# A change to a kernel

A Trainium2 kernel in Tile. Each change is traced through the code before it is run; then its result is given, and at the end why.

## The inputs

From the reference program:

~~~python
D_MODEL = 1024
BATCH = 1
SEQ = 256
DEPTH = 2
HEAD_DIM = 64
MIX_WIDTH = D_MODEL
N_MIXERS = 4
GROUP_WIDTH = MIX_WIDTH // N_MIXERS
DIL_HEADS = GROUP_WIDTH // HEAD_DIM
DIL_PATTERNS = ((128, 1), (512, 4), (2048, 16))
DIL_MAX_WIN = 2048
Q_BLOCK = 128
NSA_HEADS = GROUP_WIDTH // HEAD_DIM
NSA_CMP_LEN = 32
NSA_CMP_STRIDE = 16
NSA_CMP_HIDDEN = 256
NSA_SEL_LEN = 64
NSA_TOPN = 16
NSA_WIN = 512
NSA_BRANCHES = 3
FORCE_BONUS = 1.0e4
GLA_HEADS = 4
GLA_DV = GROUP_WIDTH // GLA_HEADS
GLA_DK = GLA_DV // 2
GLA_RANK = 16
GLA_TAU = 16.0
GLA_CHUNK = 16
S5_GROUP = 16
S5_GROUPS = GROUP_WIDTH // S5_GROUP
S5_STATE = 64
D_FF = 2752
N_EXPERTS = 8
TOP_K = 2
D_FF_EXPERT = 3584
N_SOFTMAX_HEADS = DIL_HEADS + NSA_HEADS
EPS = 1e-6
NEG_INF = -1e30
PROJ_WIDTH = sum(w for _, w in PROJ_LAYOUT)
kernel_name = "hybrid_parallel_mixer_block"
~~~

The reference program's inputs, by name, type and shape:

~~~text
x: float32 [1, 256, 1024]
norm1_g: float32 [2, 1024]
w_in: float32 [2, 1024, 2460]
dil_qk_g: float32 [2, 2, 64]
nsa_qk_g: float32 [2, 4, 64]
nsa_cmp_pos: float32 [2, 2, 32, 64]
nsa_cmp_w1: float32 [2, 2, 2048, 256]
nsa_cmp_w2: float32 [2, 2, 256, 64]
gla_wa2: float32 [2, 16, 128]
gla_ba: float32 [2, 128]
gla_norm_g: float32 [2, 64]
s5_a_re: float32 [2, 16, 64]
s5_a_im: float32 [2, 16, 64]
s5_b_re: float32 [2, 16, 64, 16]
s5_b_im: float32 [2, 16, 64, 16]
s5_c_re: float32 [2, 16, 16, 64]
s5_c_im: float32 [2, 16, 16, 64]
s5_d: float32 [2, 256]
s5_log_dt: float32 [2, 16]
s5_glu_w: float32 [2, 256, 256]
s5_glu_b: float32 [2, 256]
out_norm_g: float32 [2, 1024]
w_out: float32 [2, 1024, 1024]
norm2_g: float32 [2, 1024]
ffn_w_gate: float32 [1, 1024, 2752]
ffn_w_up: float32 [1, 1024, 2752]
ffn_w_down: float32 [1, 2752, 1024]
moe_router_w: float32 [1, 1024, 8]
moe_router_b: float32 [1, 8]
moe_w_gate: float32 [1, 8, 1024, 3584]
moe_w_up: float32 [1, 8, 1024, 3584]
moe_w_down: float32 [1, 8, 3584, 1024]
~~~

## The kernel

This version passes the check below. Parts that the changes do not touch are left out, as marked.

~~~python
import math
from contextlib import ExitStack
import numpy as np
import concourse.bass as bass
import concourse.tile as tile
from concourse import mybir
F32 = mybir.dt.float32
F32R = mybir.dt.float32r
I32 = mybir.dt.int32
AF = mybir.ActivationFunctionType
ALU = mybir.AluOpType
AX = mybir.AxisListType
E = mybir.EngineType
P = 128
# ... lines 15 to 20 left out
NE = 8
# ... lines 22 to 35 left out
TWO_PI = 2.0 * math.pi
PI_A = 6.28125
PI_B = 0.0019350051879882812
# ... lines 39 to 42 left out
PI_C = TWO_PI - PI_A - PI_B
# ... lines 44 to 57 left out
PARW = _o
CST = {}
_o = 0
for _n, _w in (("id", 128), ("o256", 128), ("b64", 128), ("sl", 32), ("hm", 4), ("h2", 2), ("du", 256)):
    CST[_n] = (_o, _w)
    _o += _w
CSTW = _o
# ... lines 65 to 70 stand in the diff
CA = {"bd": (0, 1024), "bn": (1024, 1024), "cb": (2048, 128), "cv": (2176, 128)}
CAW = 2304
def _constants():
    c = np.zeros((P, CSTW), np.float32)
    def put(n, v):
        o, w = CST[n]
        c[:, o:o + w] = np.asarray(v, np.float32).reshape(P, w)
# ... lines 78 to 82 left out
    put("sl", (p[:, None] % 32 == np.arange(32)[None, :] % 16) & (np.arange(32)[None, :] % 16 < 15)
# ... lines 84 to 113 left out
    mult = (d <= 128).astype(np.float64) + (d % 4 == 0) + (d % 16 == 0)
# ... lines 115 to 120 left out
    sl = (2.0 ** (-2.0 * np.arange(4) - 1))[None, None, :, None]
    dist = tt - (cc * 16 + 31)
    val = (dist >= 0) & (cc < 15) & (sl > 0)
    a[:, 0:1024] = bd.reshape(P, -1)
    a[:, 1024:2048] = bn.reshape(P, -1)
    a[:, 2048:2176] = np.where(val, -sl * dist, NEGB).reshape(P, -1)
    a[:, 2176:2304] = val.reshape(P, -1)
    return c, g, a, cm
def _layout(inp):
# ... lines 130 to 135 left out
    def put(n, l, v, rows=slice(None)):
# ... lines 137 to 140 left out
    for l in range(L):
# ... lines 142 to 157 left out
        put("wa2", l, f["gla_wa2"][l], slice(0, 16))
        put("wa2", l, f["gla_ba"][l][None], slice(64, 65))
# ... lines 160 to 181 left out
    def cols(l, *names):
        out = []
        for n in names:
            if isinstance(n, int):
                out.append(np.zeros((D, n), np.float32))
            else:
                o, w = OFF[n]
                out.append(f["w_in"][l][:, o:o + w])
# ... lines 190 to 213 left out
    for g in range(FFG):
        a, b = 256 * g, min(256 * g + 256, D_FF)
        for i, k in enumerate(("ffn_w_gate", "ffn_w_up")):
# ... lines 217 to 225 left out
    moe = np.empty((NE, 7, 6, P, 2048), np.float32)
    for i, k in enumerate(("moe_w_gate", "moe_w_up")):
        w = f[k][0].reshape(NE, 2, 4, P, 7, 512)
        moe[:, :, 2 * i:2 * i + 2] = w.transpose(0, 4, 1, 3, 2, 5).reshape(NE, 7, 2, P, 2048)
    w = f["moe_w_down"][0].reshape(NE, 7, 2, 2, P, D)
    moe[:, :, 4:6] = w.transpose(0, 1, 2, 4, 3, 5).reshape(NE, 7, 2, P, 2048)
# ... lines 232 to 235 left out
class Build:
# ... lines 237 to 244 left out
    def mm(self, out, lhsT, rhs, start, stop):
        self.nc.tensor.matmul(out, lhsT, rhs, start=start, stop=stop, skip_group_check=True)
    def weights(self, cx, name, ring, hl, keep=0):
        self.ring, self.nhl, self.iraw, self.ihl, self.keep = ring, hl, 0, 0, keep
        if ring.strip("w"):
            self.wx = cx.enter_context(self.tc.tile_pool(name=name, bufs=1, side="right", reuse_waits="tile"))
    def load(self, src, cuts=1, halves=2):
# ... lines 252 to 254 left out
        for c in range(cuts):
            s = slice(2048 // cuts * c, 2048 // cuts * (c + 1))
            s = slice(s.start, min(s.stop, 1024 * halves))
# ... lines 258 to 262 left out
    def split(self, raw, g=None, tail=None, start=1, key=None, place=None):
        out = []
        for j, r in enumerate(raw):
            eng = g[j] if type(g) is tuple else g
            if key is not None and LO[self.l][2 * key + j] == "g":
                eng = self.nc.gpsimd
            if place and j == 0:
                hi, lo = place
                r = r.rearrange("p (a b) -> p a b", a=8)
            else:
                i = self.ihl % (HL + self.nhl)
                self.ihl += 1
                pool, n = (self.wx, self.nhl) if i < self.nhl else (self.wp, HL)
                hi = pool.tile([P, 1024], F32R, name="whi", tag="whi", bufs=n)
                lo = pool.tile([P, 1024], F32R, name="wlo", tag="wlo", bufs=n)
            self.last_hi = self.nc.scalar.activation(hi, r, AF.Copy).ins
            def sub(lo=lo, r=r, hi=hi, eng=eng or self.nc.vector):
                self.last_lo = eng.tensor_sub(lo, r, hi.bitcast(F32)).ins
            if tail is not None and j >= start:
                tail.append(sub)
            else:
                sub()
            out.append((hi, lo))
        return out
# ... lines 287 to 294 left out
    def rsqrt(self, pool, out, in_, scale, tag):
        nc = self.nc
        nc.scalar.activation(out, in_, AF.Ln, bias=self.eps, scale=scale)
        nc.scalar.activation(out, out, AF.Exp, scale=-0.5)
    def run(self):
        tc, nc, a = self.tc, self.nc, self.a
        with ExitStack() as ctx:
# ... lines 302 to 304 left out
            self.id = cp.tile([P, P], F32, name="id")
# ... lines 306 to 309 left out
            with tc.tile_pool(name="tabp", bufs=1, reuse_waits="tile") as self.tabp:
                s5p = self.tabp.tile([P, 72], F32, name="s5p")
                nc.scalar.dma_start(s5p, a["s5p"])
                for T in range(2):
                    for h in range(2):
                        c = slice(512 * h, 512 * h + 512)
# ... lines 316 to 352 left out
    def reduce_(self, pool, x, n, inv, parts):
        g = self.nc.vector
        k, r, t = (pool.tile([P, n], F32, name=f"rd{i}", tag=f"rd{i}") for i in range(3))
        g.tensor_scalar(k, x, inv, MAGIC, op0=ALU.mult, op1=ALU.add)
        g.tensor_scalar(k, k, -MAGIC, None, op0=ALU.add)
# ... lines 358 to 362 left out
    def exp_acc(self, out, in_, pool, n, coef):
# ... lines 364 to 369 left out
        g.tensor_scalar(k, k, 127.0, 8388608.0, op0=ALU.add, op1=ALU.mult)
        g.tensor_copy(ti, k)
        g.tensor_mul(out, q[:, 0], ti.bitcast(F32))
    def s5_setup(self, s5p):
# ... lines 374 to 380 left out
        with tc.tile_pool(name="s5t", bufs=1, side="right") as sp:
# ... lines 382 to 392 left out
            _, r = self.reduce_(sp, th, n, 1.0 / TWO_PI, (PI_A, PI_B, PI_C))
# ... lines 394 to 398 left out
            g.tensor_scalar(c, c, 1.0, None, op0=ALU.add)
# ... lines 400 to 402 left out
            g.tensor_scalar(c, m1, -2.0, 1.0, op0=ALU.mult, op1=ALU.add)
# ... lines 404 to 406 left out
            g.tensor_scalar(m1, m1, -0.5, 1.5, op0=ALU.mult, op1=ALU.add)
# ... lines 408 to 411 left out
            g.tensor_scalar(k, k, -1.0, None, op0=ALU.add)
# ... lines 413 to 422 left out
    def s5_tables(self, l, pool):
# ... lines 424 to 443 left out
        for m in range(8):
            for i in range(6, 8):
# ... lines 446 to 448 left out
                nc.scalar.activation(t[:, :, :w], tab[:, :, m, 0:w], AF.Copy, scale=sn)
                v.scalar_tensor_tensor(tab[:, 0, m, w:2 * w], tab[:, 0, m, 0:w], cs, t[:, 1, :w],
                                       op0=ALU.mult, op1=ALU.subtract)
                v.scalar_tensor_tensor(tab[:, 1, m, w:2 * w], tab[:, 1, m, 0:w], cs, t[:, 0, :w],
                                       op0=ALU.mult, op1=ALU.add)
        return tab
    def norm_T(self, pool, gain, hi, lo, tags, first=None):
# ... lines 456 to 460 left out
        half = [slice(512 * h, 512 * h + 512) for h in range(2)]
        with self.tc.manual_schedule(engines={E.Activation, E.DVE}):
            self.norm_body(gain, hi, lo, tags, ss, eb, rs, xn, half, first)
    def norm_body(self, gain, hi, lo, tags, ss, eb, rs, xn, half, first):
        nc, v = self.nc, self.nc.vector
        if first:
            q = self.x[:, 1, half[0]]
            v.tensor_tensor_reduce(xn[:, 1, half[0]], q, q, 1.0, 0.0, op0=ALU.mult, op1=ALU.add, accum_out=ss[:, 1, 0:1])
        for T in range(2):
            c = slice(T, T + 1)
            for h in range(2):
                if not (first and T and h == 0):
                    nc.scalar.activation(xn[:, T, half[h]], self.x[:, T, half[h]], AF.Square,
                                         accum_out=ss[:, T, h:h + 1])
                if h == 0:
                    nc.scalar.activation(eb[:, c], ss[:, T, 0:1], AF.Identity, bias=self.eps, scale=1.0 / D)
            nc.scalar.activation(rs[:, c], ss[:, T, 1:2], AF.Ln, bias=eb[:, c], scale=1.0 / D)
            nc.scalar.activation(rs[:, c], rs[:, c], AF.Exp, scale=-0.5)
            for h in range(2):
                v.tensor_scalar(xn[:, T, half[h]], self.x[:, T, half[h]], rs[:, c], None, op0=ALU.mult)
        tail = []
        if first:
            self.pre = self.split(first, tail=tail, key=0)
        for kp in range(4):
# ... lines 485 to 488 left out
                    nc.tensor.transpose(ps[:, j, T, :], xn[:, T, k * P:(k + 1) * P], self.cst_("id"))
            blocks = [(2 * kp + j, ps[:, j].rearrange("p a b -> p (a b)")) for j in range(2)]
            for k, src in blocks:
                i1 = nc.scalar.activation(hi[:, k, :], src, AF.Copy, scale=gain[:, k:k + 1])
# ... lines 493 to 497 left out
        self.last = (i1.ins, self.last_lo if first else i2.ins)
    def after(self):
        cx = ExitStack()
# ... lines 501 to 505 left out
        for _ in range(n):
            self.mm(t, w, x, True, True)
    def layer(self, l):
        tc, nc, a = self.tc, self.nc, self.a
        with ExitStack() as lx:
            self.weights(lx, f"wl{l}", "w" * RAW, 0)
            hp = lx.enter_context(tc.tile_pool(name=f"hp{l}", bufs=2, reuse_waits="tile"))
# ... lines 513 to 519 left out
    def ps(self, tag, shape, name):
        return self.pp.tile(shape, F32, name=name, tag=tag, bufs=self.psb[tag])
    def groups_T(self, hT, groups, tail=False):
        hi, lo = hT
# ... lines 524 to 547 left out
    def mixers(self, l, hp, lp):
        tc, nc, a = self.tc, self.nc, self.a
        self.l = l
        hi = hp.tile([P, 8, S], F32R, name="hhi", tag="hT")
        lo = hp.tile([P, 8, S], F32R, name="hlo", tag="hT")
# ... lines 553 to 563 left out
        self.hT = (hi, lo)
        with ExitStack() as mx:
            ap, sp, gp = (mx.enter_context(tc.tile_pool(name=f"{n}{l}", bufs=1, reuse_waits="tile"))
# ... lines 567 to 587 left out
    def wout(self, l, m):
        ws = [c for c in ORDER[l] if c in "0123"]
        W = self.split(self.load(self.a["wout"][l, m]), key=10 + m)
        first, last = m == int(ws[0]), m == int(ws[-1])
        for T in range(2):
# ... lines 593 to 614 left out
    def p_kc(self):
# ... lines 616 to 624 left out
        pc = self.ps("a", [P, 2, S], "w_cmp")
# ... lines 626 to 668 left out
    def p_gv(self):
        nc, r, lp, win = self.nc, self.r, self.lp, self.a["win"][self.l]
        hi, lo = self.hT
# ... lines 672 to 685 left out
        for T in range(2):
            nc.scalar.activation(gv[:, T], pv[T], AF.Copy)
        yield
    def p_gr(self):
        nc, r, gp, win = self.nc, self.r, self.gp, self.a["win"][self.l]
        hi, lo = self.hT
# ... lines 692 to 709 left out
        for T in range(2):
            nc.scalar.activation(sq[:, T], y[:, T], AF.Square, accum_out=ss[:, T:T + 1])
        self.rsqrt(ap, rs, ss, 1.0 / S, "xr")
        for T in range(2):
# ... lines 714 to 717 left out
                nc.tensor.transpose(t[:, k, T], y[:, T, k * P:k * P + P], self.cst_("id"))
# ... lines 719 to 745 left out
        nc.scalar.activation(out, out, AF.Exp, scale=-1.0)
# ... lines 747 to 830 left out
    def m_gla(self):
# ... lines 832 to 844 left out
        for T in range(2):
# ... lines 846 to 857 left out
        for T in range(2):
# ... lines 859 to 862 left out
        for T in range(2):
            g.tensor_mul(ST[:, T], idb, ds[:, T, :, None].to_broadcast([P, 4, P]))
        yield
        for lp in range(4):
# ... lines 867 to 871 left out
            nc.scalar.activation(E, L.rearrange("p a b c -> p a (b c)"), AF.Exp, scale=1.0 / 16)
            K = gp.tile([P, 2, S], F32, name="gK")
            v.tensor_mul(K, E, gk[:, None, :].to_broadcast([P, 2, S]))
            for j in range(2):
# ... lines 876 to 894 left out
                else:
                    self.mm(sc.rearrange("p (h t) -> p h t", h=4), K[:, j, 0:P], Q, True, True)
                    nc.scalar.activation(SX, sc.rearrange("p (h t) -> p h t", h=4), AF.Copy)
# ... lines 898 to 905 left out
        for h in range(4):
            hh = slice(64 * h, 64 * h + 64)
            self.mm(op[:, h], ST[:, 0, h], gv[:, 0, hh], True, True)
            self.mm(op[:, 4 + h], ST[:, 1, h], gv[:, 1, hh], True, False)
            self.mm(op[:, 4 + h], SX[:, h], gv[:, 0, hh], False, True)
# ... lines 911 to 913 left out
        v.tensor_reduce(ss, sq, axis=AX.X, op=ALU.add)
# ... lines 915 to 934 left out
    def softmax_seg(self, out, ps, bias, nm, den):
        nc = self.nc
        nc.vector.tensor_tensor_reduce(out, ps, bias, -0.125, 3.0e38, op0=ALU.add, op1=ALU.min, accum_out=nm)
        nc.scalar.activation(out, out, AF.Exp, bias=nm, scale=-1.0, accum_out=den)
    def m_dil(self):
# ... lines 940 to 969 left out
        pt = ap.tile([P, 4, P], F32, name="pt", bufs=2)
        nc.scalar.activation(pt, t, AF.Copy)
        for h in range(4):
            c = slice(256 + 64 * h, 256 + 64 * h + 64)
            self.mm(op[:, h], pt[:, h], gv[:, 0, c], True, True)
        yield
        for tl in range(2):
# ... lines 977 to 985 left out
            pt = ap.tile([P, 2, 2, P], F32, name="pt", bufs=2)
            nc.scalar.activation(pt, t, AF.Copy)
            for pr in range(2):
                h = 2 * tl + pr
                c = slice(256 + 64 * h, 256 + 64 * h + 64)
                for k in range(2):
                    self.mm(op[:, 4 + h], pt[:, pr, k], gv[:, k, c], k == 0, k == 1)
# ... lines 993 to 1001 left out
    def m_nsa(self):
# ... lines 1003 to 1015 left out
        nc.scalar.activation(nvT, nk[:, 1], AF.Copy)
# ... lines 1017 to 1021 left out
        for T in range(2):
            nc.tensor.transpose(t[:, T], nvT[:, T * P:T * P + P], idn)
        nc.scalar.activation(nv, t, AF.Copy)
# ... lines 1025 to 1035 left out
        for tl in range(2):
# ... lines 1037 to 1045 left out
            pt = ap.tile([P, 2, 2, P], F32, name="pt", bufs=2)
            nc.scalar.activation(pt, t, AF.Copy)
            for pr in range(2):
                for br in range(2):
                    self.mm(op[:, 4 * tl + 2 * pr + br], pt[:, pr, br], nv[:, 0, 64 * br:64 * br + 64], True, True)
            yield
        nc.scalar.activation(osb[:, 0], op, AF.Copy)
        op = self.ps("o", [P, 8, 64], "no1")
        for h in range(4):
# ... lines 1055 to 1064 left out
            pt = ap.tile([P, 2, 2, P], F32, name="pt", bufs=2)
            nc.scalar.activation(pt, t, AF.Copy)
            for br in range(2):
                for k in range(2):
                    self.mm(op[:, 2 * h + br], pt[:, br, k], nv[:, k, 64 * br:64 * br + 64], k == 0, k == 1)
            if h < 3:
                yield
        nc.scalar.activation(osb[:, 1], op, AF.Copy)
        yield
    def m_cmp(self):
# ... lines 1075 to 1079 left out
        for j in range(2):
            raws = [self.load(self.a["cw1"][self.l, i, j]) for i in range(2)]
            for jj in range(4):
                for i in range(2):
                    for e in range(2):
                        q = 2 * i + e
                        J = 2 * jj + e
                        self.mm(hid[32 * q:32 * q + 32], blk[:, i, 8 * j + J, :],
                                raws[i][J // 4][:, 256 * (J % 4):256 * (J % 4) + 256], j == 0 and jj == 0, j == 1 and jj == 3)
        hr = ap.tile([P, S], F32, name="chr", tag="nkn")
        nc.scalar.activation(hr, hid, AF.Copy)
        hp = self.ps("t", [P, 2, 32], "chT")
        for k in range(2):
            self.mm(hp[:, k], hr[:, k * P:k * P + P], self.cst_("sl"), True, True)
        hT = ap.tile([P, 2, 32], F32, name="chT")
# ... lines 1095 to 1097 left out
        self.gelu(hT, hy, [P, 2, 32])
        hV = ap.tile([P, 2, 4, 32], F32, name="chV")
        g.memset(hV, 0.0)
        g.tensor_copy(hV[:, :, :, 0:16], hT[:, :, None, 16:32].to_broadcast([P, 2, 4, 16]))
# ... lines 1102 to 1104 left out
        for k in range(2):
            self.mm(kc, w2k[:, k], hT[:, k, 0:16], k == 0, k == 1)
# ... lines 1107 to 1130 left out
        for T in range(2):
            nc.tensor.transpose(gt[:, T, 0:12], ag[32:44, T * P:T * P + P], idn[32:44, 32:44])
        ga = ap.tile([P, 2, 12], F32, name="nga")
        nc.scalar.activation(ga, gt[:, :, 0:12], AF.Exp, scale=-1.0)
        v.tensor_scalar(ga, ga, 1.0, 1e37, op0=ALU.add, op1=ALU.min)
# ... lines 1136 to 1138 left out
        for T in range(2):
# ... lines 1140 to 1143 left out
        v.scalar_tensor_tensor(cp, csv, 0.125, cb, op0=ALU.mult, op1=ALU.add)
        cm = ap.tile([P, 8], F32, name="ncm")
        v.tensor_reduce(cm, cp, axis=AX.X, op=ALU.max)
        v.tensor_sub(cp, cp, cm[:, :, None].to_broadcast([P, 8, 16]))
        nc.scalar.activation(cp, cp, AF.Exp)
        v.tensor_reduce(cm, cp, axis=AX.X, op=ALU.add)
# ... lines 1150 to 1156 left out
        for T in range(2):
# ... lines 1158 to 1161 left out
        for T in range(2):
            self.mm(oc[:, T], cpt[:, T], vb.rearrange("p h d -> p (h d)"), True, True)
        y = self.sp.tile([P, 2, S], F32, name="ny", tag="s5cc")
        nc.scalar.activation(y, oc, AF.Copy)
# ... lines 1166 to 1182 left out
    def ffn(self, l):
        tc, nc, a = self.tc, self.nc, self.a
        v = nc.vector
        with ExitStack() as cx:
            fp = cx.enter_context(tc.tile_pool(name="fp", bufs=2, reuse_waits="tile"))
            self.weights(cx, "fw", "w" * RAW + "x" * 3, 2)
            self.ihl = 1
            self.psb = {"w": 4, "y": 4}
            self.pp = cx.enter_context(tc.tile_pool(name="fpp", bufs=1, space=bass.MemoryType.PSUM, reuse_waits="tile"))
            hi = fp.tile([P, 8, S], F32R, name="fhi", bufs=1)
            lo = fp.tile([P, 8, S], F32R, name="flo", bufs=1)
            pre = self.split(self.load(a["ffn"][0, 0]))
            with tc.tile_pool(name="fnp", bufs=1, reuse_waits="tile") as npool:
                self.norm_T(npool, self.gn[:, 2 * l + 1], hi, lo, "yyyy")
            hT = (hi, lo)
            y = [[self.ps("y", [P, 512], f"fy{T}{h}") for h in range(2)] for T in range(2)]
            def gateup(g):
                with self.after():
                    Wg = self.split(self.load(a["ffn"][g, 0])) if g else pre
                    Wu = self.split(self.load(a["ffn"][g, 1], 1, 2 if g < FFG - 1 else 1))
                hs = []
                ps = [self.ps("w", [P, 2, S], "fgu") for _ in range(2)]
                if g == 0:
                    for i, W in enumerate((Wg, Wu)):
                        self.groups_T(hT, [(W[j], ps[j][:, i], True) for j in range(2)])
                for j in range(2):
                    p = ps[j]
                    if g:
                        for i, W in enumerate((Wg, Wu)):
                            if j < len(W):
                                self.groups_T(hT, [(W[j], p[:, i], True)])
                    n = P if j < len(Wu) else P // 2
                    s = fp.tile([P, S], F32, name="fs")[:n]
                    self.silu = nc.scalar.activation(s, p[:n, 0], AF.Silu).ins
                    v.tensor_mul(s, s, p[:, 1] if n == P else p[n:, 0])
                    hh = fp.tile([P, S], F32R, name="fhh", bufs=4)[:n]
                    hl = fp.tile([P, S], F32R, name="fhl", bufs=4)[:n]
                    nc.scalar.activation(hh, s, AF.Copy)
                    v.tensor_sub(hl, s, hh.bitcast(F32))
                    hs.append((hh, hl))
                return hs
            def down(g, hs):
                W = self.split(self.load(a["ffn"][g, 2]))
                tiles = [(j, T) for j in range(2) for T in range(2)]
                if g == FFG - 1:
                    tiles.sort(key=lambda q: q[1])
                for j, T in tiles:
                    hh, hl = hs[j]
                    wh, wl = (w[:hh.shape[0]] for w in W[j])
                    s = slice(T * P, T * P + P)
                    for h in range(2):
                        c = slice(512 * h, 512 * h + 512)
                        f, e = g == 0 and j == 0, g == FFG - 1 and j == 1
                        self.mm(y[T][h], hh[:, s], wh[:, c], f, False)
                        self.mm(y[T][h], hh[:, s], wl[:, c], False, False)
                        self.mm(y[T][h], hl[:, s], wh[:, c], False, e)
            pend = None
            for g in range(FFG):
                cur = gateup(g)
                if pend:
                    down(g - 1, pend)
# ... lines 1244 to 1247 left out
            down(FFG - 1, pend)
            for T in range(2):
                for h in range(2):
                    c = slice(512 * h, 512 * h + 512)
                    v.tensor_add(self.x[:, T, c], self.x[:, T, c], y[T][h])
            self.dump(f"xf{l}", self.x)
    def route(self, mo, then):
# ... lines 1255 to 1259 left out
        self.g2 = g2 = self.gn[:, 3]
# ... lines 1261 to 1268 left out
        self.order = mo.tile([P, 8], I32, name="rorder")
        self.cw2 = self.kp.tile([P, 2, 8], F32, name="cw2")
        self.ovf = self.kp.tile([P, 1], I32, name="ovf")
        lg, rank, sel = (M([2, 8], n) for n in ("rlgs", "rrank", "rsel"))
        ii, tm = (M([2, 2, 8], n) for n in ("ri", "rtm"))
        ss, rs = M([2], "rss"), M([2], "rrs")
        with tc.tile_pool(name="rt", bufs=1, reuse_waits="tile") as rp:
            rwg = rp.tile([P, 8, 8], F32, name="rwg")
# ... lines 1277 to 1283 stand in the diff
            def turned(T):
                for k in range(8):
                    nc.tensor.transpose(ps[T][k // 4][:, k % 4], self.x[:, T, k * P:k * P + P], idn)
                nc.scalar.activation(xT[:, 0:4, T], ps[T][0], AF.Copy)
                v.tensor_copy(xT[:, 4:8, T], ps[T][1])
            then(0, (g, v), None)
            square(0)
# ... lines 1291 to 1299 left out
            for T in range(2):
                v.tensor_scalar(xn[:, T], self.x[:, T], rs[:, T:T + 1], None, op0=ALU.mult)
                nc.scalar.activation(xh[:, T], xn[:, T], AF.Copy)
                g.tensor_sub(xl[:, T], xn[:, T], xh[:, T].bitcast(F32))
            for T in range(2):
                v.scalar_tensor_tensor(lg[:, T], t[:, T, 0], rs[:, T:T + 1], rb, op0=ALU.mult, op1=ALU.add)
# ... lines 1306 to 1315 left out
            v.tensor_reduce(rank, G, axis=AX.X, op=ALU.add)
        v.tensor_scalar(sel, rank, 1.5, None, op0=ALU.is_lt)
        m, w = M([2, 2], "rm"), M([2, 2], "rwt")
        pp_ = self.ps("t", [P, 2, 8], "rpos")
        tri = cm[:, 192:320]
        self.mm(pp_, tri, sel, True, False)
        self.mm(pp_[:, 1], ones, sel[:, 0], False, True)
        v.tensor_scalar(ii[:, 0], rank, 0.5, None, op0=ALU.is_lt)
        v.tensor_sub(ii[:, 1], sel, ii[:, 0])
        v.tensor_mul(tm, ii, lg[:, None].to_broadcast([P, 2, 2, 8]))
# ... lines 1326 to 1334 stand in the diff
        pm = M([8, 8], "rpm")
        no = cm[:, 456:464]
        mx = M([1], "rmx")
        def count():
            q = self.ps("t", [P, 8], "rcn")
            for T in range(2):
# ... lines 1341 to 1347 stand in the diff
            count,
            lambda: v.scalar_tensor_tensor(key, cn, 8.0, cm[:, 448:456], op0=ALU.mult, op1=ALU.add),
            lambda: v.tensor_tensor(pm, key[:, None, :].to_broadcast([P, 8, 8]),
                                    key[:, :, None].to_broadcast([P, 8, 8]), op=ALU.is_gt),
            lambda: v.tensor_reduce(erank, pm, axis=AX.X, op=ALU.add),
            lambda: v.tensor_tensor(pm, erank[:, None, :].to_broadcast([P, 8, 8]),
                                    no[:, :, None].to_broadcast([P, 8, 8]), op=ALU.is_equal),
            lambda: v.tensor_scalar(w[:, 0], w[:, 1], 1.0, None, op0=ALU.add),
# ... lines 1356 to 1361 left out
            lambda: v.tensor_reduce(key, pm, axis=AX.X, op=ALU.add),
            lambda: v.tensor_copy(self.order, key),
            lambda: v.tensor_scalar(cap, erank, NHEAVY - 0.5, 64.0, op0=ALU.is_lt, op1=ALU.mult),
            lambda: v.tensor_scalar(cap, cap, 64.0, None, op0=ALU.add),
# ... lines 1366 to 1368 left out
            lambda: v.tensor_reduce(mx, cap, axis=AX.X, op=ALU.max),
# ... lines 1370 to 1372 left out
        onehot((0,))
# ... lines 1374 to 1377 left out
        return xh, xl, Dm, slot[:, 2:4], onehot, rest
    def moe(self):
        with self.tc.tile_pool(name="kp", bufs=1, reuse_waits="tile") as self.kp:
            self.overflow(*self.experts())
    def experts(self):
        tc, nc, a = self.tc, self.nc, self.a
        v, g = nc.vector, nc.gpsimd
# ... lines 1385 to 1391 stand in the diff
            self.rw = ip.tile([P, 8, 8], F32, name="rw")
# ... lines 1393 to 1399 stand in the diff
            def then(i, eng, tail):
                pre.insert(0, self.split(raws[i], eng, tail, 0))
                if i == 0:
# ... lines 1403 to 1411 stand in the diff
                late.append((self.block + d, f))
            def source(e, c, i):
                if e == 0:
                    return a["moe"][0, c, i]
                if e not in reg:
                    reg[e] = nc.values_load(self.order[0:1, e:e + 1], engines=(E.SP,), min_val=0, max_val=NE - 1,
                                            skip_runtime_bounds_check_because="it is a rank of eight")
                return a["moe"][bass.ds(reg[e], 1), c, i].rearrange("o p f -> p (o f)")
            self.block = 0
            def get(*i):
                self.block += 1
                if pre:
                    return pre.pop()
                if i == (0, 0, 2):
                    W = third + self.split(raws[2][1:])
                else:
                    raw = self.load(source(*i), 2 if i == (NE - 1, 6, 5) else 1)
                    if i[0] >= NHEAVY and i[2] in WHOLE:
                        W = self.split(raw[:1]) + [(raw[1],)]
# ... lines 1431 to 1443 stand in the diff
                    for T in range(2):
# ... lines 1445 to 1468 stand in the diff
                    return
                wh, wl = w
                self.mm(out, x[0], wh, first, False)
                self.mm(out, x[0], wl, False, last and len(x) == 1)
                if len(x) > 1:
                    self.mm(out, x[1], wh, False, last)
            hooks = {}
            def at(i):
                for f in hooks.pop(i, ()):
# ... lines 1478 to 1485 stand in the diff
                        W = get(e, c, 2 * w + hf)
                        for kk in range(4):
                            k = 4 * hf + kk
# ... lines 1489 to 1504 stand in the diff
                    at(2 * w + 1)
                return [h, u] if few else [h]
            def turned(h):
                t = self.ps("t", [P, 4, P], "mht")
# ... lines 1509 to 1520 stand in the diff
            def turn_gate(hs, hT):
                t = turned(hs[0])
                s = mp.tile([P, 4, 64], F32, name="mfs", bufs=1)
                hT.append(s)
                later(lambda: nc.scalar.activation(s, t[:, :, 64:P], AF.Copy))
                later(lambda: v.tensor_add(s, t[:, :, 0:64], s))
                later(lambda: nc.scalar.activation(s, s, AF.Silu), 3)
# ... lines 1528 to 1535 stand in the diff
                later(lambda: v.tensor_mul(s, s, u))
                later(lambda: nc.scalar.activation(hx[:, :, 0:64], s, AF.Copy), 3)
                later(lambda: v.tensor_sub(hx[:, :, 64:P], s, hx[:, :, 0:64].bitcast(F32)), 3)
            def down(e, c, y, hT):
                for i in range(2):
                    W = get(e, c, 4 + i)
                    for jj in range(2):
                        j = 2 * i + jj
                        for hf in range(2):
                            s = slice(512 * hf, 512 * hf + 512)
                            products(y[hf], [q[:, j] for q in hT], [q[:, s] for q in W[jj]],
# ... lines 1547 to 1565 stand in the diff
                return c
            def flush(all=False):
                for due, f in late[:]:
# ... lines 1569 to 1630 stand in the diff
    def overflow(self, xh, xl):
        tc, nc, a = self.tc, self.nc, self.a
        v = nc.vector
        idn = self.cst_("id")
        n = nc.values_load(self.ovf[0:1, 0:1], min_val=0, max_val=P)
        with tc.If(n > 0), ExitStack() as cx:
            op = cx.enter_context(tc.tile_pool(name="ovp", bufs=1))
            dp = cx.enter_context(tc.tile_pool(name="ovd", bufs=1, space=bass.MemoryType.DRAM))
            self.psb = {"w": 2, "t": 1, "y": 4}
            self.pp = cx.enter_context(tc.tile_pool(name="ovps", bufs=1, space=bass.MemoryType.PSUM))
            cd = dp.tile([NE, P, 2], F32, name="ocd")
# ... lines 1642 to 1646 left out
            hT = op.tile([P, 8, S], F32, name="ohT")
            for k in range(8):
# ... lines 1649 to 1651 left out
                v.tensor_scalar(hT[:, k], t.rearrange("p a b -> p (a b)"), self.g2[:, k:k + 1], None, op0=ALU.mult)
            with tc.For_i(0, NE, 1) as e:
                cw = op.tile([P, 2], F32, name="ocw")
                nc.sync.dma_start(cw, cd[bass.ds(e, 1)].rearrange("o p t -> p (o t)"))
                y = [[self.ps("y", [P, 512], f"oy{T}{h}") for h in range(2)] for T in range(2)]
                for c in range(7):
                    ws = []
                    for i in range(6):
                        w = op.tile([P, 2048], F32, name=f"ow{i}")
                        nc.sync.dma_start(w, a["moe"][bass.ds(e, 1), c, i].rearrange("o p f -> p (o f)"))
                        ws.append(w)
                    for j in range(4):
                        p = self.ps("w", [P, 2, S], "ogu")
                        for i in range(2):
                            for k in range(8):
                                o = 512 * (k % 4) + P * j
                                self.mm(p[:, i], ws[2 * i + k // 4][:, o:o + P], hT[:, k], k == 0, k == 7)
# ... lines 1669 to 1671 left out
                        for T in range(2):
                            for hf in range(2):
                                o = 1024 * (j % 2) + 512 * hf
                                self.mm(y[T][hf], h[:, T * P:T * P + P], ws[4 + j // 2][:, o:o + 512],
                                        c == 0 and j == 0, c == 6 and j == 3)
                for T in range(2):
                    for hf in range(2):
                        c = slice(512 * hf, 512 * hf + 512)
                        v.scalar_tensor_tensor(self.x[:, T, c], y[T][hf], cw[:, T:T + 1], self.x[:, T, c],
                                               op0=ALU.mult, op1=ALU.add)
            nc.sync.dma_start(self.out, self.x)
_INS = ["x", "gn", "cst", "cg", "ca", "cm", "par", "s5p", "win", "wout", "cw1", "ffn", "moe", "rw", "rb"]
def kernel(**inputs):
# ... lines 1685 to 1696 left out
    return r.results[0]["out_0"].reshape(1, S, D)
~~~

## The check

Each version is built for the chip and then run in the instruction-level simulator with its race detector on. The run must end, and the outputs must be finite and agree with the reference within bounds. A version can fail by a data race, a semaphore race, a deadlock, NaN or inf, wrong values, a read of memory that it has not written, or a refusal by the build. The simulator fills memory that was never written with NaN and refuses most reads of bytes that still belong to an earlier tile. Tile gives a tile its slot at its first write; tiles of one tag take their slots in the order in which the code first writes them, while other ready work may be reordered; a deadlock over slots is found when the kernel is built.

## Change 1, to the kernel above

~~~diff
--- before.py
+++ after.py
@@ -65,6 +65,7 @@
 CM = {"lt": (0, 64), "iota": (64, 128), "tri": (192, 128), "half": (320, 128), "key": (448, 8), "no": (456, 8)}
 CMW = 464
 NHEAVY = 4
+LAG = 3
 WHOLE = (1, 4)
 CG = {"M": (0, 1280), "mk": (1280, 448)}
 CGW = 1728
@@ -1277,7 +1278,7 @@
             g.tensor_mul(rwg, rw, g2[:, :, None].to_broadcast([P, 8, 8]))
             xT = rp.tile([P, 8, 2, P], F32, name="rxT")
             xn = rp.tile([P, 2, D], F32, name="rxn")
-            ps = [[self.ps(n, [P, 4, P], "rtr") for _ in range(2)] for n in "wc"]
+            ps = [[self.ps(n, [P, 4, P], "rtr") for _ in range(2)] for n in "wy"]
             t = self.ps("t", [P, 2, 8, 8], "rlg")
             square = lambda T: nc.scalar.activation(xn[:, T], self.x[:, T], AF.Square, accum_out=ss[:, T:T + 1])
             root = lambda T: self.rsqrt(mo, rs[:, T:T + 1], ss[:, T:T + 1], 1.0 / D, "nr")
@@ -1326,9 +1327,9 @@
         v.tensor_reduce(m, tm, axis=AX.X, op=ALU.add)
         v.tensor_mul(pos, pp_, sel)
         def onehot(group):
-            c = CM["half" if group[0] >= NHEAVY else "iota"][0]
             for T in range(2):
                 for i, n in enumerate(group):
+                    c = CM["half" if n >= NHEAVY else "iota"][0]
                     q = slot[:, T, n:n + 1] if n else pos[:, T, 0:1]
                     v.tensor_scalar(Dm[:, T, i], cm[:, c:c + P], q, None, op0=ALU.is_equal)
         cn, key, erank, cap = (M([8], n) for n in ("rcn", "rkey", "rer", "rcap"))
@@ -1341,7 +1342,7 @@
                 self.mm(q, ones, sel[:, T], T == 0, T == 1)
             v.tensor_copy(cn, q)
         def arrange():
-            pt = self.mp.tile([P, 4, 8, 8], F32, name="rpt", tag="DT")
+            pt = self.mp.tile([P, 4, 8, 8], F32, name="rpt", tag="DTf", bufs=1)
             v.tensor_mul(pt, table[:, :, None, :].to_broadcast([P, 4, 8, 8]), pm[:, None].to_broadcast([P, 4, 8, 8]))
             v.tensor_reduce(slot, pt, axis=AX.X, op=ALU.add)
         rest = [
@@ -1385,7 +1386,7 @@
         idn = self.cst_("id")
         with ExitStack() as cx:
             ip = cx.enter_context(tc.tile_pool(name="ip", bufs=1, side="right", reuse_waits="tile"))
-            self.weights(cx, "mw", "wwabcdefghiwww", 1, 14)
+            self.weights(cx, "mw", "wwabcdefghwww", 1, 13)
             raws = [self.load(a["moe"][0, 0, i]) for i in range(2)]
             self.rb = ip.tile([P, 8], F32, name="rb")
             self.cm = ip.tile([P, CMW], F32, name="cm")
@@ -1393,7 +1394,7 @@
             for t, src in ((self.rw, a["rw"].rearrange("p (k e) -> p k e", k=8)), (self.rb, a["rb"]), (self.cm, a["cm"])):
                 tc.keep_in_program_order(nc.sync.dma_start(t, src))
             mo = cx.enter_context(tc.tile_pool(name="mo", bufs=1, reuse_waits="tile"))
-            self.psb = {"w": 3, "y": 2, "t": 1, "c": 2}
+            self.psb = {"w": 2, "y": 2, "z": 2, "t": 1, "c": 1}
             self.pp = cx.enter_context(tc.tile_pool(name="mpp", bufs=1, space=bass.MemoryType.PSUM, reuse_waits="tile"))
             pre = []
             cx.enter_context(tc.manual_schedule(engines={E.Activation, E.DVE, E.Pool}))
@@ -1403,9 +1404,12 @@
                     raws.append(self.load(a["moe"][0, 0, 2]))
             xh, xl, Dm, comb, onehot, rest = self.route(mo, then)
             mp = self.mp = cx.enter_context(tc.tile_pool(name="mp", bufs=2, reuse_waits="tile"))
-            Xh, Xl = (mp.tile([P, 8, 3, P], F32R, name=n, bufs=1) for n in ("Xh", "Xl"))
+            X = mp.tile([P, 8, 7, P], F32R, name="X", bufs=1)
             def place(e):
-                return (1 + e // 2 % 2) if e % 2 else 0
+                return e % 2 if e < NHEAVY else 2 + (e - NHEAVY) % 2
+            def stationary(e, k):
+                u = place(e)
+                return [X[:, k, i] for i in ((u, u + 4) if e < NHEAVY else (u,))]
             late = []
             reg = {0: 0}
             def later(f, d=2):
@@ -1431,13 +1435,15 @@
                     else:
                         W = self.split(raw)
                 flush()
-                if rest and i > (0, 1):
-                    rest.pop(0)()
+                for f in rest[:4]:
+                    f()
+                del rest[:4]
                 return W
             def gather(group, part, tag):
                 n = len(group)
                 m = 4 // n
-                sl = slice(0, place(group[1]) + 1, place(group[1])) if n > 1 else slice(place(group[0]), place(group[0]) + 1)
+                a_, b_ = place(group[0]), place(group[-1])
+                sl = slice(a_, b_ + 1, max(b_ - a_, 1))
                 p = self.ps(tag, [P, m, n, P], "mgat")
                 for j in range(m):
                     c = slice((m * part + j) * P, (m * part + j) * P + P)
@@ -1445,24 +1451,24 @@
                         r = Dm[:, T, 0:n]
                         self.mm(p[:, j], xh[:, T, c], r, T == 0, False)
                         self.mm(p[:, j], xl[:, T, c], r, False, T == 1)
-                few = group[0] >= NHEAVY
-                hi, lo = (slice(0, 64), slice(64, P)) if few else (slice(0, P),) * 2
                 def out():
                     for j in range(m):
                         k = m * part + j
-                        nc.scalar.activation(Xh[:, k, sl, hi], p[:, j, :, hi], AF.Copy, scale=self.g2[:, k:k + 1])
+                        nc.scalar.activation(X[:, k, sl], p[:, j], AF.Copy, scale=self.g2[:, k:k + 1])
                     for j in range(m):
                         k = m * part + j
-                        v.scalar_tensor_tensor((Xh if few else Xl)[:, k, sl, lo], p[:, j, :, lo], self.g2[:, k:k + 1],
-                                               Xh[:, k, sl, hi].bitcast(F32), op0=ALU.mult, op1=ALU.subtract)
+                        for i, e in enumerate(group):
+                            o = X[:, k, place(e) + 4] if e < NHEAVY else X[:, k, place(e), 64:P]
+                            q = slice(0 if e < NHEAVY else 64, P)
+                            v.scalar_tensor_tensor(o, p[:, j, i, q], self.g2[:, k:k + 1], X[:, k, place(e), q].bitcast(F32),
+                                                   op0=ALU.mult, op1=ALU.subtract)
                 return out
-            def slots(i):
-                t = self.ps("t", [P, 2, P], "mdt")
+            def slots(e, i):
+                t = self.ps("c", [P, 2, P], "mdt")
                 for T in range(2):
                     nc.tensor.transpose(t[:, T], Dm[:, T, i].bitcast(F32), idn)
-                DT = mp.tile([P, 2, P], F32R, name="DT")
-                later(lambda: nc.scalar.activation(DT, t, AF.Copy))
-                return DT
+                DT[e] = mp.tile([P, 2, P], F32R, name="DT", tag="DT" if e < NHEAVY else "DTf", bufs=1)
+                later(lambda: nc.scalar.activation(DT[e], t, AF.Copy))
             def products(out, x, w, first, last):
                 if len(w) == 1:
                     self.mm(out, x[0].bitcast(F32), w[0], first, last)
@@ -1478,8 +1484,6 @@
                     f()
             def gateup(e, c):
                 few = e >= NHEAVY
-                j = place(e)
-                ps = []
                 for w in range(2):
                     p = self.ps("w", [P, 512], f"mgu{w}")
                     for hf in range(2):
@@ -1489,16 +1493,14 @@
                             w_ = W[kk // 2]
                             n, o = (4, p.rearrange("p (a b) -> p a b", a=4)) if len(w_[0].shape) == 3 else (512, p)
                             s = slice(n * (kk % 2), n * (kk % 2) + n)
-                            x = [q[:, k, j] for q in ((Xh,) if few else (Xh, Xl))]
-                            products(o, x, [q[:, s] for q in w_], k == 0, k == 7)
+                            products(o, stationary(e, k), [q[:, s] for q in w_], k == 0, k == 7)
                         if hf == 0:
                             at(2 * w)
-                    ps.append(p)
                     if w == 0:
                         h = mp.tile([P, 512], F32, name="mgs" if few else "mh", tag="mh", bufs=1)
                         later(lambda p=p: nc.scalar.activation(h, p, AF.Copy if few else AF.Silu))
                     elif few:
-                        u = mp.tile([P, 512], F32, name="mus", tag="mhl", bufs=1)
+                        u = mp.tile([P, 512], F32, name="mus", bufs=1)
                         later(lambda p=p: nc.scalar.activation(u, p, AF.Copy))
                     else:
                         later(lambda p=p: v.tensor_mul(h, h, p))
@@ -1509,12 +1511,9 @@
                 for j in range(4):
                     nc.tensor.transpose(t[:, j], h[:, j * P:j * P + P], idn)
                 return t
-            def turn(hs, hT, last=False):
+            def turn(hs, hT):
                 t = turned(hs[0])
-                if last:
-                    hh, hl = (q[:, 0:4, 0] for q in (Xh, Xl))
-                else:
-                    hh, hl = (mp.tile([P, 4, P], F32R, name=n, tag=n, bufs=1) for n in ("mhh", "mhl"))
+                hh, hl = (mp.tile([P, 4, P], F32R, name=n, tag=n, bufs=1) for n in ("mhh", "mhl"))
                 hT += [hh, hl]
                 later(lambda: nc.scalar.activation(hh, t, AF.Copy))
                 later(lambda: v.tensor_sub(hl, t, hh.bitcast(F32)))
@@ -1528,8 +1527,8 @@
             def turn_up(hs, hT, last=False):
                 t = turned(hs[1])
                 s = hT.pop()
-                u = mp.tile([P, 4, 64], F32, name="mfu", tag="mhl", bufs=1)
-                hx = Xh[:, 0:4, 0] if last else mp.tile([P, 4, P], F32R, name="mhx", tag="mhh", bufs=1)
+                u = mp.tile([P, 4, 64], F32, name="mfu", bufs=1)
+                hx = X[:, 0:4, 0] if last else mp.tile([P, 4, P], F32R, name="mhx", tag="mhh", bufs=1)
                 hT.append(hx)
                 later(lambda: nc.scalar.activation(u, t[:, :, 64:P], AF.Copy))
                 later(lambda: v.tensor_add(u, t[:, :, 0:64], u))
@@ -1547,19 +1546,20 @@
                                      c == 0 and j == 0, c == 6 and j == 3)
                     at(4 + i)
             def rows(e, hf):
-                return [t[:, 4 * hf:4 * hf + 4, place(e)] for t in (Xh, Xl)]
+                return [X[:, 4 * hf:4 * hf + 4, i] for i in (place(e), place(e) + 4 if e < NHEAVY else 6)]
             def collect(e, y):
                 for hf in range(2):
                     yh, yl = rows(e, hf)
                     q = y[hf].rearrange("p (a b) -> p a b", a=4)
                     later(lambda yh=yh, q=q: nc.scalar.activation(yh, q, AF.Copy), 1 + hf)
                     later(lambda yl=yl, yh=yh, q=q: v.tensor_sub(yl, q, yh.bitcast(F32)), 1 + hf)
-            def combine(e, DT, T, hf):
+                later(lambda: done.add(e), 2)
+            def combine(e, T, hf, tag="c"):
                 yh, yl = rows(e, hf)
-                p = self.ps("c", [P, 512], "mco")
+                p = self.ps(tag, [P, 512], "mco")
                 q = p.rearrange("p (a b) -> p a b", a=4)
-                self.mm(q, DT[:, T], yh, True, False)
-                self.mm(q, DT[:, T], yl, False, True)
+                self.mm(q, DT[e][:, T], yh, True, False)
+                self.mm(q, DT[e][:, T], yl, False, True)
                 c = slice(512 * hf, 512 * hf + 512)
                 later(lambda: v.scalar_tensor_tensor(
                     self.x[:, T, c], p, comb[:, T, e:e + 1], self.x[:, T, c], op0=ALU.mult, op1=ALU.add))
@@ -1569,62 +1569,89 @@
                     if all or due <= self.block:
                         late.remove((due, f))
                         f()
-            third = self.split(raws[2][:1], g, place=[t[:, :, 2] for t in (Xh, Xl)])
+            third = self.split(raws[2][:1], g, place=[X[:, :, i] for i in (3, 6)])
             for part in range(2):
-                gather((0,), part, "c")()
-            prev = None
-            DT = [None] * NE
-            groups = {0: ((1,), 4, 5, 2), 1: ((2, 3), 1, 2, 4), 3: ((4, 5), 1, 2, 4), 5: ((6, 7), 1, 2, 4)}
+                gather((0,), part, "cz"[part])()
+            done, DT = set(), [None] * NE
+            rest.insert(11, lambda: done.add("order"))
+            jobs = []
+            def job(f, *a, after=None):
+                jobs.append((after, lambda: f(*a)))
+            def hot(group):
+                def f():
+                    onehot(group)
+                    done.add(group)
+                later(f, 1)
+            def fetch(group, part):
+                later(gather(group, part, "c"))
+            def prepare(group):
+                job(hot, group, after="order")
+                for part in range(2 * len(group)):
+                    job(fetch, group, part, after=group)
+            def results(e):
+                for hf in range(2):
+                    for T in range(2):
+                        job(combine, e, T, hf, after=e)
+            job(slots, 0, 0)
+            prepare((1, NHEAVY))
+            job(slots, NHEAVY, 1)
+            for e in range(NHEAVY - 1):
+                group = tuple(i for i in (e + 2, NHEAVY + 1 + e) if NHEAVY > i or i > NHEAVY)
+                results(e)
+                job(slots, e + 1, 0)
+                prepare(group)
+                results(NHEAVY + e)
+                job(slots, group[-1], len(group) - 1)
+            results(NHEAVY - 1)
+            def work():
+                if jobs and (jobs[0][0] is None or jobs[0][0] in done):
+                    jobs.pop(0)[1]()
             def hook(i, f):
                 hooks.setdefault(i, []).append(f)
-            for e in range(NE):
-                y = [self.ps("y", [P, 512], f"my{i}") for i in range(2)]
-                for c in range(7):
-                    hT = []
-                    if prev:
-                        pe, pc, py, ph = prev
-                        if len(ph) == 1:
-                            hook(1, lambda: turn(ph, hT))
-                        else:
-                            hT.append(half)
-                            hook(0, lambda: turn_up(ph, hT))
-                    if e and c == 1:
-                        for hf in range(2):
-                            for T in range(2):
-                                hook(1 + 2 * hf, lambda T=T, hf=hf: combine(e - 1, DT[e - 1], T, hf))
-                    if e in groups:
-                        group, hot, first, n = groups[e]
-                        if first <= c < first + n:
-                            hook(1, lambda: later(gather(group, c - first, "c")))
-                    h = gateup(e, c)
-                    if len(h) > 1:
-                        box = []
-                        hook(4, lambda: turn_gate(h, box))
-                    if prev:
-                        down(pe, pc, py, hT)
-                        if pc == 6:
-                            collect(pe, py)
-                    for i in sorted(hooks):
-                        at(i)
-                    half = box[0] if len(h) > 1 else None
-                    prev = (e, c, y, h)
-                    if e < 2 and c == 0:
-                        DT[e] = slots(0)
-                    if e and e % 2 == 0 and c in (2, 4):
-                        DT[e + c // 4] = slots(c // 4)
-                    if e in groups and c == hot:
-                        later(lambda group=group: onehot(group), 1)
-            pe, pc, py, ph = prev
+            prev, half, ys = None, None, {}
+            many, few = ([(e, c) for e in r for c in range(7)] for r in (range(NHEAVY), range(NHEAVY, NE)))
+            order = many[:LAG]
+            for i, q in enumerate(few):
+                order += [q] + many[LAG + i:LAG + i + 1]
+            for e, c in order:
+                if c == 0:
+                    ys[e] = [self.ps("y" if e < NHEAVY else "z", [P, 512], f"my{i}") for i in range(2)]
+                hT = []
+                if prev:
+                    pe, pc, ph = prev
+                    if len(ph) == 1:
+                        hook(1, lambda: turn(ph, hT))
+                    else:
+                        hT.append(half)
+                        hook(0, lambda: turn_up(ph, hT))
+                for i in (1, 3, 5):
+                    hook(i, work)
+                h = gateup(e, c)
+                box = []
+                if len(h) > 1:
+                    hook(4, lambda: turn_gate(h, box))
+                if prev:
+                    down(pe, pc, ys[pe], hT)
+                    if pc == 6:
+                        collect(pe, ys[pe])
+                for i in sorted(hooks):
+                    at(i)
+                half = box[0] if box else None
+                prev = (e, c, h)
+            pe, pc, ph = prev
             flush(True)
+            while jobs:
+                jobs.pop(0)[1]()
+                flush(True)
             hT = [half]
             turn_up(ph, hT, True)
             flush(True)
-            down(pe, pc, py, hT)
-            collect(pe, py)
+            down(pe, pc, ys[pe], hT)
+            collect(pe, ys[pe])
             flush(True)
             for hf in range(2):
                 for T in range(2):
-                    c = combine(pe, DT[pe], T, hf)
+                    c = combine(pe, T, hf, "cw"[T])
                     flush(True)
                     (nc.scalar if T else nc.sync).dma_start(self.out[:, T, c], self.x[:, T, c])
         return xh, xl
~~~

### Trace

1. Diff walk.
- `LAG = 3` is new; the route's transpose banks move from tags "w","c" to "w","y".
- `onehot` picks iota or half per expert; `rpt` takes tag "DTf", bufs 1.
- Weight ring: 14 letters become 13, keep becomes 13.
- `psb` becomes w2 y2 z2 t1 c1.
- `Xh`/`Xl` (3 places each) become `X` with 7 slots; `place` has a new return, `stationary` is new.
- `get` runs four `rest` items per call, from the first call.
- `gather`, `slots`, `rows`, `collect`, `combine` index `X` and `DT[e]`; `mus`, `mfu` get own tags.
- The expert loop becomes interleaved heavy and light steps with a job queue.

2. PSUM: 2+2+2+1+1 = 8 banks of 2 KiB, and every tile is at most 512 fp32. The route's transposes take two "w" and two "y" tiles, matching bufs 2 each. The Trainium skill gives 8 banks per partition, so the pool fits exactly.

3. SBUF: `X` is 7·8·128·4 = 28672 bytes against 2·3·4096 = 24576, so +4096. `mus` adds 2048 and `mfu` 1024. `DT` with two slots becomes "DT" plus "DTf", 1024 each, unchanged. One letter leaves the ring; a raw tile of 2048 fp32 is 8192 bytes. Net is −1024 if each letter is one raw tile; the ring's allocation line is left out. Growth is not the trouble here.

4. Slot selection. Groups from the job loop: (1,4), then e=0 gives (2,5), e=1 gives (3,6), e=2 drops 4 and gives (7,). Places: 1,2 → `slice(1,3,1)`; 0,3 → `slice(0,4,3)`; 1,2 again; 3 → `slice(3,4,1)`. Each slice has n elements, so `X[:, k, sl]` matches `p[:, j]`. Parts: 2·len(group) with m = 4/n covers k 0 to 7 in each case.

5. Light gather. Activation fills all 128 columns of the place with hi, then DVE overwrites columns 64:P with p·g2 − hi, reading `X[..., 64:P]` and writing the same bytes element for element. The "half" key must repeat slots in both halves, as the old code also needed, since it took lo from `p[:, j, :, 64:P]` and subtracted hi taken from columns 0:64. The value is therefore the same: hi left, lo right.

6. Is `third` in slots 3 and 6 overwritten before use? It is consumed at get 3, (0,0,2). Slot 3 is next written by group (2,5), slot 6 by `collect(4)`, both many steps later. Shape [P,8,128] still takes the n = 4 branch. Closed.

7. Does expert 4's gather finish before its first step? `order` is many 0,1,2, then few0 at position 3; few i is at 3+2i up to i = 25, many 3+i at 4+2i. Step 0 makes four gets. Hook 1 runs `slots(0,0)`. Gets 1–3 run rest indices 0–11, so "order" is in `done` before hook 3, where `hot` is queued, due at get 5. Step 1 (gets 5–10): hooks 1, 3, 5 fetch parts 0–2. Step 2: hook 1 (after get 12) fetches part 3, due at get 14; hook 3 runs `slots(4,1)`. Step 3's `gateup` starts at get 17. Slot 2 is written in time, and slots 1,5 long before many7 at position 12.

8. Is index 11 after `arrange` and the order copy? Printed items are `count`=0 through `w[:, 0]`=5; then lines 1356 to 1361 are left out, then the key reduce and the order copy. Three items in those six lines would put the order copy at 10 and the insertion right behind it. The lines that decide it are missing, so this remains the least supported point. `values_load` of `order` for e=4 comes at get 17, when at four items per get a list of twenty-odd is done or nearly so.

9. Middle trip. Expert 0 ends at many6, position 10; `collect(0)` is called in step 11 and its writes plus `done.add(0)` flush by step 12's second get, before hook 1. Combines take step 12 hooks 1,3,5 and step 13 hook 1; `slots(1,0)` is hook 3, `hot((2,5))` hook 5. Fetches run in step 14 and step 15 hook 1, flushed by step 15's get 4. Expert 5 starts at position 17, expert 2 at 26. Places 0, 4 are refilled only after the combines read them in code order.

10. Light results: few6 is position 15, collected in step 16, combined in steps 17–18, then `slots(5,1)`. `Dm[:, T, 1]` still holds expert 5, because `hot((3,6))` is queued later, behind `slots(2,0)`, in step 27. Its fetches end in step 29; expert 6 starts at 31 and place 2 was released in step 18.

11. Late trips: results(2) at step 40, `slots(3,0)` and `hot((7,))` in 41, fetches in 42; expert 7 starts at 45. results(6): few20 at 43, collected in 44, combined from 45, then `slots(7,0)`, index len−1 = 0, right. results(3): many27 at 52, collected in 53, combined in 54 and 55. `jobs` is then empty; otherwise `while jobs` drains it.

12. Slot 6 is shared by the light experts' low results. `collect(5)` comes in step 30, after the combines of 4; `collect(7)` comes at the end. The final `hx` in `X[:, 0:4, 0]` overwrites expert 2's results, used since step 41. No live bytes are lost.

13. Could tags with one buffer deadlock? "c": a job at block b queues its reader at b+2, and hooks 1,3,5 sit at gets 2,4,6, so the reader is emitted during the next hook's get, before the new tile's first write. "t": `turn_gate` at get 5 is read by get 1 of the next step, before `turn_up` at hook 0; `turn` at get 2 is read by get 4, before hook 4. "DT"/"DTf": each new `slots` follows the previous expert's results in the job list. "rpt" uses "DTf" before `DT[4]`. No reader follows a waiting writer.

14. "w" with two buffers: the first tile's reader is due at get 4 and the second's at get 6; the next step's first write is at get 7. "mh": `turn` at hook 1 reads the old h before the new tile is made. "mus": written at get 6, read at the next step's hook 0. "mhh" is filled by get 4 and used at gets 5 and 6. `y` for expert 1 is first written in step 13, after `collect(0)`'s reads in step 12; "z" for expert 5 is first written in step 18, after step 17's reads.

15. Accumulation: each `y[hf]` owns a bank, and interleaving heavy and light uses separate tags, so one `start` does not clear another's bits. The Trainium skill states that a first matmul clears bits for the whole bank and quadrants; inside `gather` each region completes before the next opens.

16. No fault follows from the printed lines. The riskiest access is `hot((1,4))` reading `slot`, closed as far as shown by `rest.insert(11, ...)` with `after="order"`; next is light slot reuse, closed by the job order. The forecast is a pass, with the left-out rest items and ring code as the doubt.

Verdict before the run: it passes the check (chance of passing: 80 in 100).

### Result

The version passed the check. It also gave the right result on a Trainium2 chip.

## Why change 1 passed

A near version read memory that it had not written, or went out of bounds:

~~~text
RuntimeError: Attempt to read data for sbuf tensor X_5607 (id: 817) accessed memory that's potentially conflicting with
  - rxT_5490 (line 1279, 
~~~

From that version to this one:

~~~diff
--- before.py
+++ after.py
@@ -1436,7 +1436,7 @@
                         W = self.split(raw)
                 flush()
-                for _ in range(2):
-                    if rest and self.block > 3:
-                        rest.pop(0)()
+                for f in rest[:4]:
+                    f()
+                del rest[:4]
                 return W
             def gather(group, part, tag):
@@ -1574,5 +1574,5 @@
                 gather((0,), part, "cz"[part])()
             done, DT = set(), [None] * NE
-            rest.append(lambda: done.add("order"))
+            rest.insert(11, lambda: done.add("order"))
             jobs = []
             def job(f, *a, after=None):
~~~

The tightest place is the first light step. `order` puts `(4, 0)` fourth, so its `gateup` starts at get 17 and reads `X[:, k, 2]`, which only the four `fetch` jobs of group (1, 4) fill.

`if pre: return pre.pop()` leaves `get` before any `rest` item. Likely two gets leave so (the second `then` call is not printed), so items 0 to 11 run in gets 3 to 5. `hot` is queued after get 6 and runs in get 7. The fetches come after gets 8, 10, 12 and 14, and the last write is emitted in get 16, one get before the read.

The near version ran two items per get from get 4, with the marker last. At least eleven items are printed, so the marker came no earlier than get 9 and `hot` no earlier than the hook after get 10. The last fetch then follows get 18, after the products with k = 6 and 7 are issued. Bytes of `X` that the light step reads were not yet written and still held `rxT`, as the message says; the slot is likely 2, since none is named. The rule, that most reads of bytes that still belong to an earlier tile are refused, comes from the check.

The trace in hindsight. Step 7 decided it by asking the right question, but its count is false. Step 1 has the same slip: `get` runs `rest` items not "from the first call" but from the first call that does not return from `pre`. "Gets 1–3 run rest indices 0–11": get 1 returns from `pre`, so at most 0 to 7 run by get 3. If two gets return so, 0 to 7 is still all that has run at hook 3, after get 4, so `hot` is likely queued only after get 6. "Step 1 (gets 5–10): hooks 1, 3, 5 fetch parts 0–2" is likely parts 0 and 1 at hooks 3 and 5, the last write falling in get 16, not 14, and `slots(4,1)` at hook 5 of step 2. One get remains.

Step 8 rested on left-out lines ("Three items in those six lines"). Step 3's ring size was also unprinted; the build settles that it fits. Step 14 says that the old `h` is read "before the new tile is made"; the `mp.tile` call in fact comes before hook 1, and only the new tile's first write comes after the read, so its conclusion stands.

To carry over. When work is fed through hooks and delays counted in calls, count the calls that return early and compare the last emitted write with the first read of each slot.
